# A change to a kernel

A Trainium2 kernel in raw Bass. Each change is traced through the code before it is run; then its result is given, and at the end why.

## The inputs

From the reference program:

~~~python
D_MODEL = 2048
BATCH = 1
SEQ = 256
DEPTH = 1
N_MIXERS = 4
HEAD_DIM = 128
N_HEADS = D_MODEL // HEAD_DIM
Q_BLOCK = 128
EPS = 1e-6
FOX_FGATE_BIAS = 2.0
MLA_Q_RANK = 512
MLA_KV_RANK = 512
MLA_NOPE = 128
MLA_ROPE = 64
MLA_V = 128
ROPE_THETA = 10000.0
SGU_CHUNK = 128
SGU_WIDTH = D_MODEL
SGU_GROUP_DIM = 128
SGU_GROUPS = SGU_WIDTH // SGU_GROUP_DIM
D_FF = 5632
CONV_WIDTH = 3
CHUNK = 64
HG_HEADS = 8
HG_DK = 128
HG_DV = 128
HG_WIDTH = HG_HEADS * HG_DV
AT_HEADS = 16
AT_DH = 64
AT_WIDTH = AT_HEADS * AT_DH
LEFT_CHUNKS = 8
BAND = (LEFT_CHUNKS + 1) * CHUNK
REL_CLIP = 256
N_REL = 2 * REL_CLIP + 1
D_FF_2 = 4 * D_MODEL
N_BRANCH = 2
D_IN = 4 * HG_WIDTH + 3 * AT_WIDTH + N_BRANCH * D_MODEL
SPLIT_POINTS = (HG_WIDTH, 2 * HG_WIDTH, 3 * HG_WIDTH, 4 * HG_WIDTH,
                4 * HG_WIDTH + AT_WIDTH, 4 * HG_WIDTH + 2 * AT_WIDTH, 4 * HG_WIDTH + 3 * AT_WIDTH)
_drawn_inputs = setup_inputs
def setup_inputs(seed=0):
    out = dict(first_inputs(seed))
    for name, value in second_inputs(seed + 1).items():
        if name != "x":
            out[name + "_2"] = value
    return out
def setup_inputs(seed=0):
    import zlib
    import numpy as np
    out = dict(_drawn_inputs(seed))
    spreads = {}
    factors = {'ffn_conv_b': 7.111,
     'hg_norm_w_2': 25.502,
     'rel_bias_2': 24.554,
     'norm_mix_w_2': 6.469,
     'norm_mlp_w_2': 16.437,
     'norm_final_w_2': 7.393}
    for name, (base, spread) in spreads.items():
        noise = np.random.default_rng([zlib.crc32(name.encode()), seed]).standard_normal(out[name].shape)
        drawn = base * np.exp(spread * noise) if base else spread * noise
        out[name] = __import__('jax').numpy.asarray(drawn.astype(out[name].dtype))
    for name, factor in factors.items():
        out[name] = (out[name] * factor).astype(out[name].dtype)
    return out
~~~

## The kernel

This version passes the check below. Parts that the changes do not touch are left out, as marked.

~~~python
from contextlib import ExitStack
import numpy as np
import concourse.bass as bass
from concourse import mybir
ALU = mybir.AluOpType
ACT = mybir.ActivationFunctionType
AX_X, AX_XY = mybir.AxisListType.X, mybir.AxisListType.XY
F32 = mybir.dt.float32
F32R = mybir.dt.float32r
U8 = mybir.dt.uint8
P = 128
T = 256
TT = T // P
D = 2048
KT = D // P
EPS = 1e-6
BIG = 1e30
CW = 512
JT = CW // P
RING = 4
AHEAD = RING - 1
# ... lines 22 to 27 stand in the diff
FFN1 = D_FF // CW
HG_H = 8
HG_W = HG_H * P
AT_H = 16
AT_D = 64
AT_W = AT_H * AT_D
REL = 256
LEVELS = 8
D_FF_2 = 4 * D
FFN2 = D_FF_2 // CW
C_ID, C_CAUSAL, C_BAND, C_END = 0, 128, 384, 640
G_MIX, G_FFN, G_MIX2, G_MLP2, G_FQ, G_FK, G_LB, G_END = 0, 16, 32, 48, 64, 65, 66, 82
def constants():
    r = np.arange(P)
    c = np.zeros((P, C_END), np.float32)
# ... lines 43 to 45 left out
    until = np.zeros((P, 2 * P), np.float32)
    until[:, :P] = r[:, None] <= r[None, :]
    until[:, P:] = 1
    levels = np.zeros((P, LEVELS, P), np.float32)
# ... lines 50 to 57 left out
        self.eng, self.sem, self.base, self.n = eng, sem, 0, 0
# ... lines 59 to 68 left out
def build_program(nc, a, out):
    with ExitStack() as ctx:
        def sb(name, shape, dt=F32):
            return ctx.enter_context(nc.sbuf_tensor(name, shape, dt))
        def sem(name):
            return ctx.enter_context(nc.semaphore(name))
        raw = sb("raw", [P, RING, SLOT_K * CW])
        w_hi = sb("w_hi", [P, RING, SLOT_K * CW], F32R)
        w_lo = sb("w_lo", [P, RING, SLOT_K * CW], F32R)
        A_hi, A_lo = sb("A_hi", [P, KT, T], F32R), sb("A_lo", [P, KT, T], F32R)
        B_hi, B_lo = sb("B_hi", [P, KT, T], F32R), sb("B_lo", [P, KT, T], F32R)
        C_hi, C_lo = sb("C_hi", [P, JT, T], F32R), sb("C_lo", [P, JT, T], F32R)
        resid = sb("resid", [P, TT, D])
        const = sb("const", [P, C_END])
        levels = sb("levels", [P, LEVELS, P], U8)
        gain = sb("gain", [P, G_END])
# ... lines 85 to 87 left out
        junk = sb("junk", [P, CW])
# ... lines 89 to 110 left out
        acc = ctx.enter_context(nc.psum_tensor("acc", [P, 8, CW], F32))
        BK = [(0, 1), (2, 3), (4, 5), (6, 7)]
        D1_BANKS, D1_TURN, D1_LAST = [BK[2], BK[3], BK[2], BK[3]], [BK[0], BK[3], BK[1], BK[0]], [BK[3], BK[0], BK[1], BK[3]]
        D2_BANKS, D2_LAST = [BK[1], BK[2], BK[3], BK[1]], [BK[0], BK[2], BK[3], BK[1]]
        turn_ps = acc[:, 4:6, :].rearrange("p b c -> p (b c)")
        pair3 = acc[:, 6:8, :].rearrange("p b c -> p (b c)")
        landed = [sem(f"landed{i}") for i in range(RING)]
        w_hi_ready, w_lo_ready, slot_done = sem("w_hi_ready"), sem("w_lo_ready"), sem("slot_done")
        x_in = [sem(f"x_in{c}") for c in range(NCH)]
        ident_in, const_in, tab_in, f_kept = sem("ident_in"), sem("const_in"), sem("tab_in"), sem("f_kept")
        x_early, w_early, mix_in, mix_turned = sem("x_early"), sem("w_early"), sem("mix_in"), sem("mix_turned")
        early_turned, early_hi, early_lo = sem("early_turned"), sem("early_hi"), sem("early_lo")
        w0_hi, w0_lo = sem("w0_hi"), sem("w0_lo")
# ... lines 124 to 132 left out
        turned, turn_act, turn_dve = sem("turned"), sem("turn_act"), sem("turn_dve")
# ... lines 134 to 144 left out
            sem("f_log"), sem("log_f"), sem("cum_turned"), sem("cum_kept"))
        qk_block, qk_sent, qk_back, qk_kept = sem("qk_block"), sem("qk_sent"), sem("qk_back"), sem("qk_kept")
        half_block, half_sent, half_back, half_scaled = (
            sem("half_block"), sem("half_sent"), sem("half_back"), sem("half_scaled"))
        cum_out, gate_in, bias_made = sem("cum_out"), [sem(f"gate_in{g}") for g in range(GROUPS)], sem("bias_made")
        scored, masked, exped, probs = sem("scored"), sem("masked"), sem("exped"), sem("probs")
# ... lines 151 to 157 stand in the diff
        hg_sig, gate2_sig = sem("hg_sig"), sem("gate2_sig")
        tile_done, last_added, last_squared = sem("tile_done"), sem("last_added"), sem("last_squared")
        last_rstd, gained, scaled_act, scaled_dve = sem("last_rstd"), sem("gained"), sem("scaled_act"), sem("scaled_dve")
        act_self, dve_self, pool_self = sem("act_self"), sem("dve_self"), sem("pool_self")
        block = ctx.enter_context(nc.Block())
        def rounds(slots):
            assert slots % RING == 0
            return slots // RING
# ... lines 166 to 168 left out
        B3 = rounds(2 * SPC + NCH * JT // SLOT_K)
# ... lines 170 to 174 left out
        B7 = rounds(SPC + NCH * JT // SLOT_K)
# ... lines 176 to 179 left out
        TN_X, TN_RES1, TN_VALUE, TN_DOWN1 = 0, 4, 8, 9
# ... lines 181 to 245 left out
        tabs = unit(8)[:, 0:5 * P].rearrange("p (k c) -> p k c", k=5)
        mix_rows = unit(8)[0:KT, 5 * P:6 * P]
# ... lines 248 to 280 left out
        def in_turn(w):
            return w.rearrange("p (h n) -> p n h", h=2)
        def columns(o):
            return o.rearrange("p (n h) -> p n h", h=2)
# ... lines 285 to 289 left out
        def _(sp):
            x = a["x"].rearrange("b (t p) d -> p (b t) d", p=P)
            def load(R, p, w, row, col, wait=True):
                ring = p % RING
                if wait:
                    sp.wait_ge(w_lo_ready, RING * R + p - AHEAD)
                src = w[row:row + SLOT_K * P, bass.ds(col, CW)].rearrange("(k p) n -> p k n", p=P)
                sp.dma_start(raw[:, ring, :].rearrange("p (k n) -> p k n", k=SLOT_K), src).then_inc(landed[ring], 16)
            def fox_body(R, g, first=False):
# ... lines 299 to 313 stand in the diff
                sp.dma_start(raw[:, 0, 0:CW], a["w1"][0:P, 0:CW]).then_inc(w_early, 16)
                sp.dma_start(raw[:, 0, CW:2 * CW], a["w1"][P:2 * P, 0:CW]).then_inc(landed[0], 16)
                sp.dma_start(resid[:, :, h:CW], x[:, :, h:CW]).then_inc(x_in[0], 16)
            fox_body(R1, 0, first=True)
            with sp.Fori(1, GROUPS) as g:
                fox_body(R1 + F1 * g, g)
            for p, (c, k) in enumerate(OUT1):
                load(R2, p, a["wo1"], k * SLOT_K * P, c * CW)
            def ups1(R, i):
                for k in range(2):
                    for s in range(SPC):
                        load(R, k * SPC + s, a["up1"], s * SLOT_K * P, i * CW + k * D_FF)
            def downs(R, p0, w, i):
                for n in range(NCH):
                    for s in range(JT // SLOT_K):
                        rows = w[bass.ds(i * CW + s * SLOT_K * P, SLOT_K * P), n * CW:(n + 1) * CW]
                        p = p0 + n * (JT // SLOT_K) + s
                        sp.wait_ge(w_lo_ready, RING * R + p - AHEAD)
                        sp.dma_start(raw[:, p % RING, :].rearrange("p (k n) -> p k n", k=SLOT_K),
                                     rows.rearrange("(k p) n -> p k n", p=P)).then_inc(landed[p % RING], 16)
            ups1(R3, 0)
            with sp.Fori(1, FFN1) as i:
# ... lines 336 to 359 left out
            for t in range(TT):
                for n in range(2):
                    for c, scaled in ((n, scaled_act), (2 + n, scaled_dve)):
                        v = slice(c * CW, (c + 1) * CW)
                        sp.wait_ge(scaled, 2 * t + n + 1)
                        sp.dma_start(o[:, t, v], resid[:, t, v]).then_inc(out_sent, 16)
            sp.wait_ge(out_sent, TT * NCH * 16)
        @block.tensor
        def _(pe):
            def gemm(R, p, hi, lo, kp, banks, first, last, late=None, half=None):
                pe.wait_ge(w_lo_ready, RING * R + p + 1)
                ring = p % RING
                for t in range(TT):
                    if late and t == 1:
                        pe.wait_ge(*late)
                    for kk in range(SLOT_K):
                        kt = kp * SLOT_K + kk
                        wh, wl = (in_turn(w[:, ring, kk * CW:(kk + 1) * CW]) for w in (w_hi, w_lo))
# ... lines 378 to 383 left out
                m.then_inc(slot_done, 1)
            def turn(src, n):
                pe.wait_ge(turn_act, n)
                pe.wait_ge(turn_dve, n)
                for j in range(JT):
                    for t in range(TT):
                        m = pe.transpose(turn_ps[:, j * T + t * P:j * T + (t + 1) * P], src(t, j), ident)
                m.then_inc(turned, 1)
            def halves(u):
                return lambda t, j: u[:, t * CW + j * P:t * CW + (j + 1) * P]
            def chunk_of_resid(c):
                return lambda t, j: resid[:, t, c * CW + j * P:c * CW + (j + 1) * P]
            def turn_pair(j0, done):
                for j in (j0, j0 + 1):
                    for t in range(TT):
                        m = pe.transpose(acc[:, 4 + j, t * P:(t + 1) * P], chunk_of_resid(0)(t, j), ident)
                m.then_inc(done, 1)
            def turn_tabs():
                pe.wait_ge(tab_in, 16)
                for k, (rows, col) in enumerate([(G_END, 0)] + [(88, P * (1 + k)) for k in range(4)]):
# ... lines 404 to 445 stand in the diff
                    o = acc[0:2 * FOX_H, 6, 0:T]
                    for kt in range(KT):
                        pe.matmul(o, fw[:, kt, :], A_hi[:, kt, :], start=kt == 0, stop=False)
                        m = pe.matmul(o, fw[:, kt, :], A_lo[:, kt, :], start=False, stop=kt == KT - 1)
                    m.then_inc(f_turned, 1)
                if p == 11:
                    pe.wait_ge(f_kept, 1)
                    for t in range(TT):
                        m = pe.transpose(acc[:, 6, T + 2 * t * FOX_H:T + 2 * (t + 1) * FOX_H],
# ... lines 455 to 458 left out
            def cumulate():
                pe.wait_ge(log_f, 1)
                pe.wait_ge(late_in, 16)
                pe.matmul(acc[0:FOX_H, 7, 0:T], logf[:, 0, :], until, start=True, stop=False)
                pe.matmul(acc[0:FOX_H, 7, P:T], logf[:, 1, :], until[:, 0:P], start=False, stop=True).then_inc(cum_turned, 1)
            def scores(n, q, k):
                pe.wait_ge(masked, n)
                for t in range(TT):
                    o = acc[:, 6, t * P:t * P + (t + 1) * P]
# ... lines 468 to 483 left out
            def fox_step(kind, g, j):
# ... lines 485 to 490 left out
                if kind == "mix":
# ... lines 492 to 495 left out
                    pe.matmul(acc[:, 5, 0:T], v(0, j), pT[:, 0, 0:T], start=True, stop=False)
                    pe.matmul(acc[:, 5, P:T], v(1, j), pT[:, 0, T:T + P], start=False, stop=True).then_inc(mixed, 1)
            def fox_pass(R, g, first=False):
                for p in range(3 * SPC):
# ... lines 500 to 503 left out
                            fox_step(kind, g - 1, j)
                    c, s = divmod(p, SPC)
                    late = None
                    if s == 0 and c == 0 and not first:
                        pe.wait_ge(z1_first, 3 * g)
# ... lines 509 to 516 stand in the diff
            fox_pass(R1 + F1, 1)
            with pe.Fori(2, GROUPS) as g:
                fox_pass(R1 + F1 * g, g)
            for p, (c, k) in enumerate(OUT1):
                for kind, j in fox_steps(p, last=True):
                    fox_step(kind, GROUPS - 1, j)
# ... lines 523 to 533 left out
                gemm(R2, p, B_hi, B_lo, k, BK[c % 2], k == 0, k == SPC - 1, late)
            def ups1(R, i, first=False):
                for p in range(2 * SPC):
                    c, s = divmod(p, SPC)
                    if first:
# ... lines 539 to 543 left out
                        if p in (0, 2, 4, 6):
                            pe.wait_ge(turn_dve, TN_RES1 + p // 2 + 1)
# ... lines 546 to 578 left out
            def level(g, k):
# ... lines 580 to 584 left out
                elif k == 0:
                    pe.wait_ge(turn_dve, tn_hg(g, 1) + 1)
# ... lines 587 to 642 left out
            for p in range(Z2 * SPC):
# ... lines 644 to 658 left out
                if p in (0, 2, 4, 6):
                    pe.wait_ge(turn_dve, TN_DOWN1 + p // 2 + 1)
# ... lines 661 to 664 left out
            for p in range(NCH * SPC):
                n, s = divmod(p, SPC)
                if p == 0:
                    pe.wait_ge(z2_out, Z2 - 1)
                    pe.wait_ge(turn_dve, TN_HG + 6)
# ... lines 670 to 675 left out
            for p in range(NCH * SPC):
# ... lines 677 to 680 left out
                if p in (0, 2, 4, 6):
                    pe.wait_ge(turn_dve, TN_MERGE + p // 2 + 1)
# ... lines 683 to 688 left out
            def ups2(R, i, first=False):
                for p in range(SPC):
                    if first:
# ... lines 692 to 696 left out
                        if p in (0, 2, 4, 6):
                            pe.wait_ge(turn_dve, TN_RES2 + p // 2 + 1)
# ... lines 699 to 712 left out
            def last_downs():
# ... lines 714 to 718 left out
                for t in range(TT):
                    for q in range(H, 2 * NCH):
                        if t == 0:
                            pe.wait_ge(w_lo_ready, RING * (R_END - 2) + q + 1)
                        o, ts = columns(acc[:, D2_LAST[q // 2][t], :]), slice(t * P, (t + 1) * P)
                        for kk in range(SLOT_K):
                            wh, wl = (in_turn(w[:, q % RING, kk * CW:(kk + 1) * CW]) for w in (w_hi, w_lo))
                            kt, last = q % 2 * SLOT_K + kk, q % 2 == 1 and kk == SLOT_K - 1
# ... lines 727 to 733 left out
        def _(act):
            chain = Chain(act, act_self)
            def split(R, p):
                q = p + AHEAD
                act.wait_ge(landed[q % RING], 16 * (R + q // RING + 1))
                if not (isinstance(R, int) and R + q // RING == 0):
                    act.wait_ge(slot_done, RING * R + p)
                act.activation(w_hi[:, q % RING, :], raw[:, q % RING, :], ACT.Copy).then_inc(w_hi_ready, 1)
            def evacuate(dst, banks, scale, after, done, func=ACT.Copy, half=None, first=None, blocks=False):
                for t in range(TT):
                    if half and t == 0:
                        act.wait_ge(*half)
                    elif not half and t == 0 or half and t == 1:
                        act.wait_ge(slot_done, after)
                    if blocks:
                        m = evacuate_blocks(dst, t, banks[t], scale)
                    else:
                        m = act.activation(halved(dst[:, t * CW:(t + 1) * CW]), in_order(acc[:, banks[t], :]), func,
                                           scale=scale[:, t:t + 1])
# ... lines 753 to 760 left out
            def square(k, c):
                act.wait_ge(squares, NCH * k + c)
                for t in range(TT):
                    m = act.activation(junk[:, :], resid[:, t, c * CW:(c + 1) * CW], ACT.Square, scale=D ** -0.5,
                                       accum_out=ssq[:, t * NCH + c:t * NCH + c + 1])
                    if t < TT - 1:
                        chain.link(m)
                m.then_inc(squares, 1)
            def operand(n, hi, kt, g=None):
                act.wait_ge(turned, on_pe(n + 1))
                if g is None:
                    m = act.activation(hi[:, kt:kt + JT, :].rearrange("p k t -> p (k t)"), turn_ps, ACT.Copy)
                else:
                    for j in range(JT):
                        m = act.activation(hi[:, kt + j, :], turn_ps[:, j * T:(j + 1) * T], ACT.Copy,
                                           scale=gain[:, g + kt + j:g + kt + j + 1])
                m.then_inc(turn_act, 1)
            def operand_back(n, src, hi, kt, g=None):
                nth = BY_BLOCK.index(n)
                act.wait_ge(half_back, 64 * (nth + 1))
                if g is not None:
                    for j in range(JT):
                        v = src.rearrange("p (a j e) -> p j a e", a=4, j=JT)[:, j]
                        m = act.activation(v, v, ACT.Copy, scale=gain[:, g + kt + j:g + kt + j + 1])
                    chain.link(m)
                act.activation(in_tokens(hi[:, kt:kt + JT, :]), from_quads(src), ACT.Copy).then_inc(turn_act, 1)
            def softmax(n, buf):
                act.wait_ge(masked, n + 1)
                for t in range(TT):
                    v = prob[:, buf, t * P:t * P + (t + 1) * P]
                    m = act.activation(v, v, ACT.Exp, scale=-1.0, bias=least[:, 2 * buf + t:2 * buf + t + 1],
                                       accum_out=psums[:, 2 * buf + t:2 * buf + t + 1])
                m.then_inc(exped, 1)
            def keep_probs(n, u=0):
                act.wait_ge(probs_turned, n + 1)
                act.wait_ge(mixed, n - u)
                act.activation(pT[:, u, :], acc[:, 7, 0:3 * P], ACT.Copy).then_inc(probs_kept, 1)
# ... lines 798 to 810 stand in the diff
            act.wait_ge(w_early, 16)
            early_split(0).then_inc(w0_hi, 1)
            act.wait_ge(early_turned, 1)
            early_operand(0).then_inc(early_hi, 1)
# ... lines 815 to 827 stand in the diff
                act.activation(conv[:, 0:3, :], acc[:, 6, P:4 * P].rearrange("p (k c) -> p k c", k=3)[:, :, 0:88], ACT.Copy)
# ... lines 829 to 849 stand in the diff
                    act.activation(lb_tmp[:, 0:16], lb_tmp[:, 0:16], ACT.Exp).then_inc(lb_exp, 1)
                if p == 9:
                    act.wait_ge(f_turned, 1)
                    act.activation(f_lin, acc[0:2 * FOX_H, 6, 0:T], ACT.Copy).then_inc(f_kept, 1)
                if p == 12:
                    act.wait_ge(f_z, 1)
                    chain.link(act.activation(f_abs, f_logit, ACT.Abs))
                    chain.link(act.activation(f_abs, f_abs, ACT.Exp, scale=-1.0))
# ... lines 858 to 875 left out
            def fox_step(kind, g, j):
                n = JT * g + j
                if kind == "turn_qk":
# ... lines 879 to 881 left out
                    act.activation(tokens(kT), of_quads(fox_k, j), ACT.Copy,
                                   scale=gain[:, G_FK:G_FK + 1]).then_inc(qk_kept, 1)
# ... lines 884 to 920 left out
            def flatten(n, first=False):
# ... lines 922 to 924 left out
                act.activation(up_f.rearrange("p (m a q) -> p m a q", m=JT * TT, a=4), from_quads(up_t),
                               ACT.Copy).then_inc(up1_flat, 1)
            def conv_tap(i, half, src, dst, done):
                for j in range(JT):
                    col = JT * i + j + half * (D_FF // P)
                    m = act.activation(dst[:, j * T:(j + 1) * T], src[:, j * T:(j + 1) * T], ACT.Identity,
                                       scale=conv[:, 2, bass.ds(col, 1)], bias=conv[:, 3, bass.ds(col, 1)])
# ... lines 932 to 944 left out
            def value_step(k, i, R):
# ... lines 946 to 952 left out
                if k == 5:
                    act.wait_ge(slot_done, RING * R)
                    gated_value(i)
            def gated_value(i, hi=C_hi):
                act.wait_ge(product, i + 1)
                act.activation(hi[:, 0:JT, :].rearrange("p k t -> p (k t)"), u_T, ACT.Copy).then_inc(gated_hi, 1)
            def ups1(R, i, first=False, at=0, last=False):
                for p in range(2 * SPC):
# ... lines 961 to 973 left out
                    if p % SPC == SPC - 1:
# ... lines 975 to 980 left out
                        act.wait_ge(slot_done, RING * R + p + 1)
# ... lines 982 to 996 left out
            for q in range(2 * NCH):
                split(R4 - 4, q)
                gate_step(q + 3, FFN1 - 1)
                if q == 2:
                    act.wait_ge(gated, FFN1 - 1)
                    act.wait_ge(turned, on_pe(TN_VALUE + 1))
# ... lines 1003 to 1011 left out
            def keep_z2(c):
                after = RING * R4 + SPC * (c + 1)
                banks = BK[c % 2]
                if c < 8:
# ... lines 1016 to 1023 left out
                    if k == 3:
                        act.wait_ge(turn_dve, tn_hg(g, 1) + 1)
                        act.wait_ge(z2_out, c + 1)
                        act.activation(unit(14), h_g, ACT.Sigmoid).then_inc(hg_sig, 1)
                elif 8 <= c < 11 or 14 <= c < 17:
# ... lines 1029 to 1034 left out
                    else:
                        act.wait_ge(*((mixed, FOX_H + 8) if g else (turn_dve, tn_hg(1, 1) + 1)))
                        evacuate(v2, banks, rstd, after, z2_out)
                else:
# ... lines 1039 to 1042 left out
                    if c == 13:
                        act.wait_ge(turn_dve, TN_HG + 6)
# ... lines 1045 to 1049 left out
            def at_step(kind, g, j):
                n = FOX_H + 8 * g + j
                pair = FOX_H + 4 * g + j // 2
                if kind == "turn_qk":
# ... lines 1054 to 1057 left out
                    act.activation(tokens(k2T), of_quads(at_k, j // 2), ACT.Copy).then_inc(qk_kept, 1)
# ... lines 1059 to 1064 left out
            for p in range(Z2 * SPC):
# ... lines 1066 to 1071 left out
                if step:
                    g, kind, k = step
                    if kind in ("turn_q", "turn_f"):
                        f = kind == "turn_f"
                        act.wait_ge(half_back, 64 * (BY_BLOCK.index(tn_hg(g, f)) + 1))
                        act.wait_ge(turn_dve, tn_hg(g, f))
# ... lines 1078 to 1080 left out
                        act.activation(as_quads(unit(14)), from_quads(hg_t), ACT.Sigmoid).then_inc(turn_act, 1)
                    if kind == "mix":
                        act.wait_ge(hg_mixed, g + 1)
                        act.wait_ge(hg_gated, g + 1)
                        act.activation(unit(14), pair3, ACT.Square, scale=P ** -0.5).then_inc(hg_square, 1)
# ... lines 1086 to 1114 left out
            def up2_operand(i, hi):
                act.wait_ge(up2_back, 64 * (i + 1))
                act.activation(in_tokens(hi[:, 0:JT, :]), from_quads(block_t), ACT.Copy).then_inc(up2_hi, 1)
            def ups2(R, i, first=False, at=2):
                for p in range(SPC):
# ... lines 1120 to 1126 left out
                    if not first and p == at:
                        act.wait_ge(slot_done, RING * R)
# ... lines 1129 to 1131 left out
                act.wait_ge(slot_done, RING * R + SPC)
# ... lines 1133 to 1168 left out
            for t in range(TT):
# ... lines 1170 to 1173 left out
                for c in range(2):
                    v = resid[:, t, c * CW:(c + 1) * CW]
                    act.activation(v, v, ACT.Copy, scale=rstd[:, t:t + 1]).then_inc(scaled_act, 1)
        @block.vector
        def _(dve):
            chain = Chain(dve, dve_self)
            f32 = lambda ap: ap.bitcast(F32)
            def split(R, p):
                q = p + AHEAD
                dve.wait_ge(w_hi_ready, RING * R + q + 1)
                dve.tensor_tensor(w_lo[:, q % RING, :], raw[:, q % RING, :], f32(w_hi[:, q % RING, :]),
                                  ALU.subtract).then_inc(w_lo_ready, 1)
            def operand(n, hi, lo, kt, g=None):
                dve.wait_ge(turn_act, n + 1)
                if g is None:
                    m = dve.tensor_tensor(flat(lo[:, kt:kt + JT, :]), turn_ps, f32(flat(hi[:, kt:kt + JT, :])), ALU.subtract)
                else:
                    for j in range(JT):
                        m = dve.scalar_tensor_tensor(
                            out=lo[:, kt + j, :], in0=turn_ps[:, j * T:(j + 1) * T],
                            scalar=gain[:, g + kt + j:g + kt + j + 1], in1=f32(hi[:, kt + j, :]),
                            op0=ALU.mult, op1=ALU.subtract)
                m.then_inc(turn_dve, 1)
            def operand_back(n, src, hi, lo, kt):
                dve.wait_ge(turn_act, n + 1)
                dve.tensor_tensor(in_tokens(lo[:, kt:kt + JT, :]), from_quads(src), f32(in_tokens(hi[:, kt:kt + JT, :])),
                                  ALU.subtract).then_inc(turn_dve, 1)
# ... lines 1201 to 1208 left out
            def chunk_of_resid(c):
                return lambda t: resid[:, t, c * CW:(c + 1) * CW]
# ... lines 1211 to 1215 left out
            def add_chunk(c, banks, after, done):
                dve.wait_ge(slot_done, after)
# ... lines 1218 to 1222 left out
            def mask_scores(n, buf, added, bank=6):
                dve.wait_ge(scored, n + 1)
                dve.memset(wait_slot, 0.0)
                for t in range(TT):
                    v = slice(t * P, t * P + (t + 1) * P)
                    m = dve.tensor_tensor_reduce(
                        out=prob[:, buf, v], in0=acc[:, bank, v], in1=added(t),
                        scale=1.0, scalar=3e38, op0=ALU.add, op1=ALU.min,
# ... lines 1231 to 1234 left out
                for t in range(TT):
                    v = prob[:, buf, t * P:t * P + (t + 1) * P]
                    m = dve.tensor_scalar(v, v, precip[:, 2 * buf + t:2 * buf + t + 1], None, ALU.mult)
                m.then_inc(probs, 1)
            def keep_mix(nth, hi, lo):
                dve.wait_ge(mixed_hi, nth + 1)
                dve.tensor_tensor(lo, acc[:, 5, 0:T].unsqueeze(1), f32(hi), ALU.subtract).then_inc(mixed_lo, 1)
            def early_operand(j):
                dve.wait_ge(*((early_hi, j + 1) if j < 3 else (turn_act, 1)))
                return dve.scalar_tensor_tensor(
                    out=A_lo[:, j, :], in0=acc[:, 4 + j, 0:T], scalar=gain[:, G_MIX + j:G_MIX + j + 1],
                    in1=f32(A_hi[:, j, :]), op0=ALU.mult, op1=ALU.subtract)
            def early_split(kk):
# ... lines 1248 to 1266 stand in the diff
                    dve.tensor_tensor(fw_lo, fw_raw.rearrange("p (k n) -> p k n", k=KT), f32(fw_hi),
                                      ALU.subtract).then_inc(f_lo, 1)
                lb0, lb1 = gain[:, G_LB:G_LB + HG_H], gain[:, G_LB + HG_H:G_LB + 2 * HG_H]
                if p == 7:
                    dve.wait_ge(tabs_kept, 1)
                    chain.link(dve.tensor_tensor(lb_tmp[:, 16:24], lb0, lb1, ALU.max))
                    dve.tensor_tensor(lb_tmp[:, 0:8], lb0, lb_tmp[:, 16:24], ALU.subtract)
                    dve.tensor_tensor(lb_tmp[:, 8:16], lb1, lb_tmp[:, 16:24], ALU.subtract).then_inc(lb_shift, 1)
                if p == 9:
# ... lines 1276 to 1278 left out
                    chain.link(dve.tensor_tensor(lbnd, lb_tmp[:, 0:8], lb_tmp[:, 16:24], ALU.mult))
                    chain.link(dve.tensor_scalar(one_lb, lbnd, -1.0, 1.0, ALU.mult, ALU.add))
# ... lines 1281 to 1293 left out
                if p == 13:
                    dve.wait_ge(f_log, 1)
                    dve.scalar_tensor_tensor(out=logf, in0=f_logit.rearrange("p (t h) -> p t h", t=TT), scalar=0.0,
                                             in1=f_abs.rearrange("p (t h) -> p t h", t=TT),
                                             op0=ALU.min, op1=ALU.subtract).then_inc(log_f, 1)
                if p == 2 * SPC:
                    dve.wait_ge(const_in, 16)
                    dve.wait_ge(cum_turned, 1)
                    dve.tensor_copy(cum, acc[0:FOX_H, 7, 0:T]).then_inc(cum_kept, 1)
# ... lines 1303 to 1310 left out
            def head_norm(u, nth):
                dve.wait_ge(head_rstd, nth)
                dve.tensor_tensor(blocked_heads(u), blocked_heads(u),
                                  head_rs.unsqueeze(1).unsqueeze(3).to_broadcast([P, 4, 2 * JT, 32]),
                                  ALU.mult).then_inc(head_normed, 1)
# ... lines 1316 to 1394 left out
            def value_step(k, i):
# ... lines 1396 to 1400 left out
                if k == 4:
                    dve.wait_ge(conv_dve, 2 * i + 2)
                    dve.tensor_tensor(u_T, u_T, g_T, ALU.mult).then_inc(product, 1)
                if k == 5:
                    gated_low(i, C_hi, C_lo)
            def gated_low(i, hi, lo):
                dve.wait_ge(gated_hi, i + 1)
                dve.tensor_tensor(flat(lo[:, 0:JT, :]), u_T, f32(flat(hi[:, 0:JT, :])), ALU.subtract).then_inc(gated, 1)
# ... lines 1409 to 1437 left out
            def last_steps(q):
                gate_step(q + 3, FFN1 - 1)
                if q == 3:
                    dve.wait_ge(turn_act, TN_VALUE + 1)
                    chain.link(conv_taps(FFN1 - 1, 1, 1, turn_ps, u_T))
                    conv_taps(FFN1 - 1, 1, 2, turn_ps, u_T).then_inc(turn_dve, 1)
                if q == 4:
                    dve.wait_ge(turn_dve, TN_VALUE + 1)
                    dve.tensor_tensor(u_T, u_T, g_T, ALU.mult).then_inc(product, 1)
# ... lines 1447 to 1465 left out
            def make_level(g, k):
                h = 1 << (k - 1)
                z = blocks_of(Z[k % 2], h)
                q, kk, r, e = (blocks_of(u, h) for u in (h_q, h_k, run, rest))
# ... lines 1470 to 1472 left out
                dve.tensor_tensor(z[:, :, 1, :], q[:, :, 1, :], r[:, :, 1, :], ALU.mult).then_inc(lv_ready, 1)
                if k < LEVELS:
                    shape = [P, 1024 // (2 * h), h]
                    chain.link(dve.tensor_tensor(e[:, :, 0, :], e[:, :, 0, :], r[:, :, 1, h - 1:h].to_broadcast(shape),
                                                 ALU.mult))
                    chain.link(dve.tensor_tensor(r[:, :, 1, :], r[:, :, 1, :], r[:, :, 0, h - 1:h].to_broadcast(shape),
                                                 ALU.mult))
            def keep_level(g, k):
# ... lines 1481 to 1486 left out
                o = turn_ps if k % 2 == 0 else pair3
# ... lines 1488 to 1491 left out
                                        heads_of(o)).then_inc(lv_kept, 1)
            for p in range(Z2 * SPC):
                split(R4, p)
                if p == 1:
                    operand(TN_DOWN1 + 3, A_hi, A_lo, 3 * JT, G_MIX2)
# ... lines 1497 to 1503 stand in the diff
                    if kind == "turn_q":
                        dve.wait_ge(turn_act, tn_hg(g, 0) + 1)
                        if g:
                            dve.wait_ge(lv_done, LEVELS + 1)
                        dve.tensor_tensor(as_quads(h_q), from_quads(hg_t), as_quads(unit(14)),
                                          ALU.mult).then_inc(turn_dve, 1)
                    if kind == "turn_f":
                        dve.wait_ge(turn_act, tn_hg(g, 1) + 1)
                        for j in range(JT):
                            h = g * JT + j
                            v = slice(j * T, (j + 1) * T)
                            m = dve.tensor_scalar(run[:, v], unit(14)[:, v], one_lb[:, h:h + 1], lbnd[:, h:h + 1],
                                                  ALU.mult, ALU.add)
                        chain.link(m)
                        scale = float(P) ** -0.5
                        dve.tensor_scalar(h_k, run, -scale, scale, ALU.mult, ALU.add).then_inc(turn_dve, 1)
# ... lines 1520 to 1529 left out
                for g, b in enumerate(HG_AT):
                    if p == b + 32:
# ... lines 1532 to 1535 left out
                        dve.tensor_tensor(Z[0], Z[0], h_g, ALU.mult).then_inc(hg_normed, 1)
# ... lines 1537 to 1544 left out
                    if p == 4 * SPC * (g + 1):
                        dve.wait_ge(hg_sig, g + 1)
                        chain.link(dve.tensor_tensor(h_g, h_g, unit(14), ALU.mult))
                        dve.tensor_tensor(heads_of(h_g), heads_of(h_g),
                                          hg_gain[:, :].unsqueeze(1).to_broadcast([P, 2 * JT, P]),
                                          ALU.mult).then_inc(hg_gated, 1)
# ... lines 1551 to 1570 left out
            for p in range(NCH * SPC):
# ... lines 1572 to 1577 left out
                if s % H == H - 1:
                    k = s // H
                    dve.wait_ge(gate2_sig, n + 1)
                    dve.wait_ge(slot_done, RING * R5 + p + 1)
# ... lines 1582 to 1584 left out
                    dve.tensor_tensor((stage_q, stage_k)[k].rearrange("p (t h n) -> p t h n", t=TT, h=2), g3,
                                      acc[:, 2 * k:2 * k + 2, :].rearrange("p t (n h) -> p t h n", h=2),
                                      ALU.mult).then_inc(merge_read, 1)
# ... lines 1588 to 1603 left out
            def up2_operand(i, hi, lo):
                dve.wait_ge(up2_hi, i + 1)
                dve.tensor_tensor(in_tokens(lo[:, 0:JT, :]), from_quads(block_t), f32(in_tokens(hi[:, 0:JT, :])),
                                  ALU.subtract).then_inc(up2_lo, 1)
            def ups2(R, i, first=False, at=2):
# ... lines 1609 to 1618 left out
                dve.tensor_tensor(block_q, block_q, block_q, ALU.mult).then_inc(up2_squared, 1)
# ... lines 1620 to 1632 left out
            def gain_chunk(c):
                dve.wait_ge(squares, NCH * 4 + c + 1)
                v = slice(c * CW, (c + 1) * CW)
                dve.tensor_tensor(resid[:, :, v], resid[:, :, v], gain_out[:, v].unsqueeze(1).to_broadcast([P, TT, CW]),
                                  ALU.mult).then_inc(gained, 1)
            def add_tile(t, c):
                dve.wait_ge(tile_done, 2 * t + c - 1)
                v = halved(resid[:, t, c * CW:(c + 1) * CW])
                dve.tensor_tensor(v, v, in_order(acc[:, D2_LAST[c][t], :]), ALU.add).then_inc(last_added, 1)
            def gain_tile(t):
                dve.wait_ge(last_squared, 2 * t + 1)
                v = slice(2 * CW, 3 * CW)
                dve.tensor_tensor(resid[:, t, v], resid[:, t, v], gain_out[:, v], ALU.mult).then_inc(gained, 1)
            def finish_tile(t):
# ... lines 1647 to 1651 left out
                dve.tensor_scalar(v, v, rstd[:, t:t + 1], None, ALU.mult).then_inc(scaled_dve, 1)
                v = resid[:, t, 3 * CW:4 * CW]
                dve.scalar_tensor_tensor(out=v, in0=v, scalar=rstd[:, t:t + 1], in1=gain_out[:, 3 * CW:4 * CW],
                                         op0=ALU.mult, op1=ALU.mult).then_inc(scaled_dve, 1)
            dve.wait_ge(gain_in, 16)
            for q in range(NCH):
                split(R_END - 2, q)
                if q % 2 == 1:
                    add_chunk(q // 2, D2_LAST[q // 2], RING * (R_END - 2) + q + 1, down2_out)
# ... lines 1661 to 1667 left out
            add_tile(1, 2)
            add_tile(1, 3)
            gain_tile(1)
            finish_tile(1)
        @block.gpsimd
        def _(pool):
# ... lines 1674 to 1681 stand in the diff
                pool.tensor_tensor(out_, mean_t[:, 0:width], nothalf[:, 0:width], ALU.pow).then_inc(done, 1)
            def norm(k):
                pool.wait_ge(sums, k + 1)
                inverse_root(rstd, ssum, TT, rstd_ready)
            def head_norm(nth):
                pool.wait_ge(head_sums, nth + 1)
# ... lines 1688 to 1735 left out
            pool.memset(near, 0.0).then_inc(filled, 1)
# ... lines 1737 to 1787 left out
            for i in range(FFN2):
# ... lines 1789 to 1795 left out
                pool.wait_ge(*((up2_lo, i) if i else (turn_dve, TN_RES2 + 3)))
# ... lines 1797 to 1819 left out
        "rows": np.concatenate([gains, taps, row_tiles("ffn_conv_b", 88)]),
# ... lines 1821 to 1832 left out
~~~

## The check

Each version is built for the chip and then run in the instruction-level simulator with its race detector on. The run must end, and the outputs must be finite and agree with the reference within bounds. A version can fail by a data race, a semaphore race, a deadlock, NaN or inf, wrong values, a read of memory that it has not written, or a refusal by the build. The simulator fills memory that was never written with NaN and refuses most reads of bytes that still belong to an earlier tile.

## Change 1, to the kernel above

~~~diff
--- before.py
+++ after.py
@@ -22,6 +22,7 @@
 SLOT_K = 2
 SPC = KT // SLOT_K
 NCH = D // CW
+ZEROS = 8
 FOX_H = 16
 GROUPS = FOX_H // JT
 D_FF = 5632
@@ -151,7 +152,7 @@
         probs_turned, probs_kept, mixed = sem("probs_turned"), sem("probs_kept"), sem("mixed")
         mixed_hi, mixed_lo = sem("mixed_hi"), sem("mixed_lo")
         gate_sig, gated = sem("gate_sig"), sem("gated")
-        filled = sem("filled")
+        filled, zeros = sem("filled"), sem("zeros")
         lv_ready, lv_done, lv_kept = sem("lv_ready"), sem("lv_done"), sem("lv_kept")
         hg_mixed, hg_square, hg_sums, hg_rstd, hg_normed = (
             sem("hg_mixed"), sem("hg_square"), sem("hg_sums"), sem("hg_rstd"), sem("hg_normed"))
@@ -299,15 +300,20 @@
                 for k in range(3):
                     for s in range(SPC):
                         p = k * SPC + s
-                        if first and p == 0:
-                            first_loads()
-                            continue
-                        if first and p < NCH:
-                            load(R, p, a["w1"], s * SLOT_K * P, g * CW + k * D, wait=False)
-                            c = slice(p * CW, (p + 1) * CW)
-                            sp.dma_start(resid[:, :, c], x[:, :, c]).then_inc(x_in[p], 16)
+                        if first and p < RING:
+                            if p == 0:
+                                first_loads()
+                            else:
+                                load(R, p, a["w1"], s * SLOT_K * P, g * CW + k * D, wait=False)
+                            if p in (1, 3):
+                                x_chunk((p + 1) // 2)
                             continue
                         load(R, p, a["w1"], s * SLOT_K * P, g * CW + k * D)
+                        if first and p == RING:
+                            x_chunk(3)
+            def x_chunk(n):
+                c = slice(n * CW, (n + 1) * CW)
+                sp.dma_start(resid[:, :, c], x[:, :, c]).then_inc(x_in[n], 16)
             def first_loads():
                 h = CW // 2
                 sp.dma_start(resid[:, :, 0:h], x[:, :, 0:h]).then_inc(x_early, 16)
@@ -404,42 +410,64 @@
                     m = pe.transpose(acc[:, 6 + k // 4, (col % CW):(col % CW) + rows], tabs[0:rows, k, :],
                                      ident[0:rows, 0:rows])
                 m.then_inc(tabs_turned, 1)
+            def wait_high(kt):
+                c, j = divmod(kt, JT)
+                pe.wait_ge(*((turn_act, c + 1) if j == JT - 1 else (early_hi, (JT - 1) * c + j + 1)))
+            def wait_low(kt):
+                c, j = divmod(kt, JT)
+                pe.wait_ge(*((turn_dve, c + 1) if j == JT - 1 else (early_lo, (JT - 1) * c + j + 1)))
+            def early_products(x, w, p, kk, start=False):
+                kt = p * SLOT_K + kk
+                for t in range(TT):
+                    m = pe.matmul(columns(acc[:, BK[0][t], :]), x[:, kt, t * P:(t + 1) * P],
+                                  in_turn(w[:, p % RING, kk * CW:(kk + 1) * CW]), start=start, stop=False)
+                return m
             def gemm_first():
+                wait_high(0)
+                pe.wait_ge(w0_hi, 1)
+                early_products(A_hi, w_hi, 0, 0, start=True)
+                pe.wait_ge(x_in[0], 16)
+                turn_pair(2, turned)
+                pe.wait_ge(w0_lo, 1)
+                early_products(A_hi, w_lo, 0, 0)
+                wait_low(0)
+                early_products(A_lo, w_hi, 0, 0)
+                wait_high(1)
+                pe.wait_ge(w_hi_ready, 1)
+                early_products(A_hi, w_hi, 0, 1)
+                wait_low(1)
+                early_products(A_lo, w_hi, 0, 1)
+                pe.wait_ge(w_lo_ready, 1)
+                early_products(A_hi, w_lo, 0, 1).then_inc(slot_done, 1)
+            def gemm_early(p, chunk=None):
+                pe.wait_ge(w_hi_ready, p + 1)
                 for kk in range(SLOT_K):
-                    pe.wait_ge(early_hi, kk + 1)
-                    pe.wait_ge((w0_hi, w_hi_ready)[kk], 1)
-                    wh, wl = (in_turn(w[:, 0, kk * CW:(kk + 1) * CW]) for w in (w_hi, w_lo))
-                    o = [columns(acc[:, b, :]) for b in BK[0]]
-                    for t in range(TT):
-                        pe.matmul(o[t], A_hi[:, kk, t * P:(t + 1) * P], wh, start=kk == 0, stop=False)
-                    pe.wait_ge((w0_lo, w_lo_ready)[kk], 1)
-                    for t in range(TT):
-                        pe.matmul(o[t], A_hi[:, kk, t * P:(t + 1) * P], wl, start=False, stop=False)
-                    pe.wait_ge(early_lo, kk + 1)
-                    for t in range(TT):
-                        m = pe.matmul(o[t], A_lo[:, kk, t * P:(t + 1) * P], wh, start=False, stop=False)
-                    if kk == 0:
-                        pe.wait_ge(x_in[0], 16)
-                        turn_pair(2, turned)
+                    wait_high(p * SLOT_K + kk)
+                    early_products(A_hi, w_hi, p, kk)
+                if chunk:
+                    pe.wait_ge(x_in[chunk], 16)
+                    turn(chunk_of_resid(chunk), TN_X + chunk)
+                for kk in range(SLOT_K):
+                    wait_low(p * SLOT_K + kk)
+                    early_products(A_lo, w_hi, p, kk)
+                pe.wait_ge(w_lo_ready, p + 1)
+                for kk in range(SLOT_K):
+                    m = early_products(A_hi, w_lo, p, kk)
                 m.then_inc(slot_done, 1)
+            pe.wait_ge(zeros, 1)
+            for _ in range(ZEROS):
+                pe.matmul(acc[:, 7, 0:P], junk[:, 0:P], junk[:, 0:P], start=True, stop=True)
             pe.wait_ge(ident_in, 16)
+            pe.wait_ge(x_early, 16)
+            turn_pair(0, early_turned)
             pe.wait_ge(mix_in, 16)
             pe.transpose(acc[:, 3, 0:KT], mix_rows, ident[0:KT, 0:KT]).then_inc(mix_turned, 1)
             def first_steps(p):
-                if p == 0:
-                    pe.wait_ge(x_early, 16)
-                    turn_pair(0, early_turned)
-                if p == 1:
-                    pe.wait_ge(turn_dve, TN_X + 1)
-                if p in (1, 2, 3):
-                    pe.wait_ge(x_in[p], 16)
-                    turn(chunk_of_resid(p), TN_X + p)
-                if p in (2, 4):
-                    pe.wait_ge(turn_dve, TN_X + 1 + p // 2)
-                if p == 4:
+                if p == 6:
+                    wait_low(2 * p + 1)
                     turn_tabs()
-                if p == 6:
-                    pe.wait_ge(turn_dve, NCH)
+                if p == 7:
+                    wait_low(2 * p + 1)
                 if p == 9:
                     pe.wait_ge(f_lo, 1)
                     pe.wait_ge(tabs_kept, 1)
@@ -509,8 +537,11 @@
                         late = z1_out, 3 * g
                     if s == 0 and c == 2:
                         pe.wait_ge(z1_out, 3 * g + 1)
-                    if first and p == 0:
-                        gemm_first()
+                    if first and p <= 5:
+                        if p == 0:
+                            gemm_first()
+                        else:
+                            gemm_early(p, {1: 1, 3: 2, 5: 3}.get(p))
                         continue
                     gemm(R, p, A_hi, A_lo, s, BK[c % 2], s == 0, s == SPC - 1, late, z1_half if s == SPC - 1 else None)
             fox_pass(R1, 0, first=True)
@@ -798,13 +829,20 @@
             def keep_mix(n, nth, dst):
                 act.wait_ge(mixed, n + 1)
                 act.activation(dst, acc[:, 5, 0:T].unsqueeze(1), ACT.Copy).then_inc(mixed_hi, 1)
+            act.dma_start(mix_rows, a["rows"][0:KT, :]).then_inc(mix_in, 16)
             act.dma_start(ident, a["const"][:, C_ID:C_ID + P]).then_inc(ident_in, 16)
-            act.dma_start(mix_rows, a["rows"][0:KT, :]).then_inc(mix_in, 16)
             act.wait_ge(mix_turned, 1)
             chain.link(act.activation(gain[:, G_MIX:G_MIX + KT], acc[:, 3, 0:KT], ACT.Copy))
             def early_operand(j):
                 return act.activation(A_hi[:, j, :], acc[:, 4 + j, 0:T], ACT.Copy,
                                       scale=gain[:, G_MIX + j:G_MIX + j + 1])
+            def x_operand(c):
+                act.wait_ge(turned, c + 1)
+                for j in range(JT):
+                    kt = c * JT + j
+                    act.activation(A_hi[:, kt, :], turn_ps[:, j * T:(j + 1) * T], ACT.Copy,
+                                   scale=gain[:, G_MIX + kt:G_MIX + kt + 1]).then_inc(
+                                       turn_act if j == JT - 1 else early_hi, 1)
             def early_split(kk):
                 v = slice(kk * CW, (kk + 1) * CW)
                 return act.activation(w_hi[:, 0, v], raw[:, 0, v], ACT.Copy)
@@ -815,13 +853,13 @@
             early_operand(1).then_inc(early_hi, 1)
             act.wait_ge(landed[0], 16)
             early_split(1).then_inc(w_hi_ready, 1)
-            act.dma_start(tabs[0:88, :, :], a["rows"].rearrange("(k r) c -> r k c", k=5)).then_inc(tab_in, 16)
             act.wait_ge(turned, 1)
             early_operand(2).then_inc(early_hi, 1)
             early_operand(3).then_inc(turn_act, 1)
             split(0, 1 - AHEAD)
             split(0, 2 - AHEAD)
-            operand(TN_X + 1, A_hi, JT, G_MIX)
+            x_operand(1)
+            act.dma_start(tabs[0:88, :, :], a["rows"].rearrange("(k r) c -> r k c", k=5)).then_inc(tab_in, 16)
             def keep_tabs():
                 act.wait_ge(tabs_turned, 1)
                 act.activation(gain[:, KT:G_END], acc[:, 6, KT:G_END], ACT.Copy)
@@ -829,21 +867,22 @@
                 chain.link(act.activation(conv[:, 3, :], acc[:, 7, 0:88], ACT.Copy))
                 act.activation(fq_scale, gain[:, G_FQ:G_FQ + 1], ACT.Copy, scale=-float(P) ** -0.5).then_inc(tabs_kept, 1)
             def first_steps(p):
-                if p in (0, 1):
-                    operand(TN_X + 2 + p, A_hi, (2 + p) * JT, G_MIX)
+                if p in (1, 3):
+                    x_operand(2 + p // 2)
                 if p == 2:
-                    act.wait_ge(filled, 3)
-                if 2 <= p <= 5:
-                    square(0, p - 2)
-                if p == 2:
+                    act.wait_ge(zeros, 1)
+                if p in (2, 4, 5, 6):
+                    square(0, max(p - 3, 0))
+                if p == 4:
                     act.dma_start(f_bias, a["b_f"].partition_broadcast(P)).then_inc(f_in, 16)
                     act.dma_start(fw_raw.rearrange("p (k n) -> p k n", k=KT),
                                   a["w1"][:, 3 * D:3 * D + FOX_H].rearrange("(k p) n -> p k n", p=P)).then_inc(f_in, 16)
-                if p == 4:
-                    keep_tabs()
                 if p == 6:
                     act.wait_ge(f_in, 32)
                     act.activation(fw_hi, fw_raw.rearrange("p (k n) -> p k n", k=KT), ACT.Copy).then_inc(f_hi, 1)
+                    keep_tabs()
+                if p == 7:
+                    act.wait_ge(filled, 2)
                     act.wait_ge(rstd_ready, 1)
                 if p == 8:
                     act.wait_ge(lb_shift, 1)
@@ -1248,19 +1287,28 @@
                 v = slice(kk * CW, (kk + 1) * CW)
                 dve.wait_ge((w0_hi, w_hi_ready)[kk], 1)
                 return dve.tensor_tensor(w_lo[:, 0, v], raw[:, 0, v], f32(w_hi[:, 0, v]), ALU.subtract)
+            def x_operand(c):
+                for j in range(JT):
+                    kt = c * JT + j
+                    dve.wait_ge(*((turn_act, c + 1) if j == JT - 1 else (early_hi, (JT - 1) * c + j + 1)))
+                    dve.scalar_tensor_tensor(
+                        out=A_lo[:, kt, :], in0=turn_ps[:, j * T:(j + 1) * T], scalar=gain[:, G_MIX + kt:G_MIX + kt + 1],
+                        in1=f32(A_hi[:, kt, :]), op0=ALU.mult, op1=ALU.subtract).then_inc(
+                            turn_dve if j == JT - 1 else early_lo, 1)
+            dve.memset(junk[:, :], 0.0).then_inc(zeros, 1)
             early_split(0).then_inc(w0_lo, 1)
             early_operand(0).then_inc(early_lo, 1)
             early_operand(1).then_inc(early_lo, 1)
             early_split(1).then_inc(w_lo_ready, 1)
-            early_operand(2)
+            early_operand(2).then_inc(early_lo, 1)
             early_operand(3).then_inc(turn_dve, 1)
             split(0, 1 - AHEAD)
             split(0, 2 - AHEAD)
-            operand(TN_X + 1, A_hi, A_lo, JT, G_MIX)
+            x_operand(1)
             def first_steps(p):
-                if p in (0, 1):
-                    operand(TN_X + 2 + p, A_hi, A_lo, (2 + p) * JT, G_MIX)
-                if p == 5:
+                if p in (1, 3):
+                    x_operand(2 + p // 2)
+                if p == 6:
                     sum_squares(0)
                 if p == 6:
                     dve.wait_ge(f_hi, 1)
@@ -1497,7 +1545,7 @@
                     sum_squares(2)
                     dve.wait_ge(hg_gain_in, 16)
                     dve.wait_ge(levels_made, 1)
-                    dve.wait_ge(filled, 5)
+                    dve.wait_ge(filled, 4)
                 step = hg_step(p)
                 if step:
                     g, kind, k = step
@@ -1674,8 +1722,6 @@
             chain = Chain(pool, pool_self)
             pool.memset(nothalf, -0.5).then_inc(filled, 1)
             pool.memset(eps, EPS).then_inc(filled, 1)
-            pool.memset(junk[:, :], 0.0).then_inc(filled, 1)
-            pool.wait_ge(filled, 3)
             pool.memset(final_ssq[:, :, NCH:NCH + 1], EPS).then_inc(filled, 1)
             def inverse_root(out_, mean, width, done):
                 chain.link(pool.tensor_tensor(mean_t[:, 0:width], mean, eps[:, 0:width], ALU.add))
~~~

### Trace

1. The hunks, in order.
 - `ZEROS = 8`.
 - New semaphore `zeros`.
 - SP: x chunks 1 to 3 are issued after loads 1, 3 and 4; buffers `resid`, `x_in`.
 - PE: `wait_high`, `wait_low`, `early_products`, a new `gemm_first`, `gemm_early`, eight matmuls of `junk` into bank 7, and `turn_pair(0, ...)` moved up. Banks 0, 1, 4 to 7; semaphores `early_hi`, `early_lo`, `turn_act`, `turn_dve`, `slot_done`.
 - `fox_pass`: slots 0 to 5 take the early path.
 - ACT: DMA order, `x_operand`, `tabs` DMA later, steps p = 1 to 7 moved, `filled, 3` replaced by `zeros, 1` and `filled, 2`.
 - DVE: memset of `junk`, `x_operand`, moved steps, `filled` 5 becomes 4.
 - Pool: the memset of `junk` and `pool.wait_ge(filled, 3)` are removed.

2. Counts of `early_hi` and `early_lo`. ACT increments `early_hi` for j = 0, 1, 2 of each chunk and `turn_act` for j = 3. After chunk 0 it is 3, after chunk 1 it is 6, after chunk 3 it is 12. `wait_high(13)` would ask for 3*3+1+1 = 11, the j = 1 increment of chunk 3. DVE now also increments on `early_operand(2).then_inc(early_lo, 1)`, so `early_lo` has the same numbering. Each semaphore has one incrementing engine. The counts close.

3. Can the pipeline of slots lock up?
 - PE slot 0 ends with `slot_done` 1 after `w_lo_ready` 1. Slot 1 needs `w_hi_ready` 2 and turns chunk 1, needing `turn_act` 1 and `turn_dve` 1 from the early operands.
 - Slots 2 and 3 use kt 4 to 7, chunk 1. Slot 3 needs `w_hi_ready` 4, made by ACT's `split` at p = 0. It turns chunk 2, so `turned` is 3, which ACT's p = 1 awaits.
 - Slot 4 needs `w_hi_ready` 5 (ACT p = 1, before `x_operand(2)`). Slot 5 needs 6 (ACT p = 2, `slot_done` 2) and turns chunk 3. ACT p = 3 awaits `turned` 4 after `slot_done` 3, already given.
 - SP issues chunk 3 after load 4, which waits only for `w_lo_ready` 1.
 - Slot 6 waits `early_lo` 11, slot 7 `turn_dve` 4, both from DVE p = 3. No cycle appears.

4. `junk`. DVE writes it and raises `zeros`; PE reads it after `pe.wait_ge(zeros, 1)`. ACT's `square(0, 0)` overwrites it at p = 2, after `x_operand(2)` saw `turned` 3, an increment of a later PE instruction; the Trainium skill's TensorE page says matmuls start and complete in program order. The read-then-write closes. Bank 7 is then rewritten by `turn_pair(2, turned)` on the same engine. An F32 matmul operand is legal, as with `until`.

5. Squares and tabs. `max(p - 3, 0)` for p = 2, 4, 5, 6 gives chunks 0, 1, 2, 3, each behind a `turned` that followed its `x_in`. `keep_tabs` at ACT p = 6 needs `tabs_turned`, raised by PE before slot 6. DVE p = 7 needs `tabs_kept` later. These close.

6. PSUM banks in `x_operand`. `turn_ps` is banks 4 and 5, with T = 256 columns per j, so j = 0, 1 share bank 4 and j = 2, 3 share bank 5. ACT raises `early_hi` after j = 0 and goes straight on to read j = 1 in bank 4. DVE, woken by `early_hi` 4 in chunk 1, reads j = 0 in bank 4. Does any wait keep the two apart? ACT waits on nothing between its j's, and DVE waits only for its own j. Formerly `dve.wait_ge(turn_act, n + 1)` held DVE until ACT had read all four. The early operands used `acc[:, 4 + j, ...]`, one bank each, so their overlap was harmless. The skill's PSUM page says any two engines on one bank and quadrant collide, ScalarE read with VectorE read included, even at disjoint columns. Both cover all 128 partitions, and each access is some hundreds of nanoseconds long, so the overlap recurs for j = 0/1 and for j = 2/3 of chunks 1, 2 and 3. Whether the simulator reports read against read is not shown.

7. The removed Pool wait. `nothalf` and `eps` are written by Pool memsets. `pool.wait_ge(filled, 3)` stood behind them, and `inverse_root` reads `eps` in `mean_t = mean + eps` and `nothalf` in the `pow`. What orders those reads now? `norm(0)` waits `sums` 1, which comes from DVE's `sum_squares(0)`, behind ACT's `squares`; neither ACT before p = 7 nor DVE at p = 6 waits on `filled`. ACT's new `act.wait_ge(filled, 2)` stands beside `rstd_ready`, and so comes after the sums that wake the first `norm`. The sums path therefore carries no order from the memsets.

8. Is program order on Pool enough? Inside `inverse_root` the add is linked with `chain.link` before the `pow` reads `mean_t`, on the same partitions, so this kernel treats same-engine write-then-read as needing a wait. On the chip each Q7 core would read partitions it wrote itself, so stale data is less likely there. Lines 1688 to 1735 are left out and could hold a Pool wait or link before the first `norm`; on the printed lines the order for `eps` is missing.

9. `filled` counts. Now `nothalf`, `eps`, `final_ssq` and `near` give 4, matching DVE's `filled, 4`. This closes.

10. Weighing. Values, counts and progress hold. Two accesses lack order: the ACT and DVE reads of one PSUM bank in `x_operand`, which overlap on any natural schedule, and the Pool read of `eps` after the wait was dropped. Both belong to the same class. The first is met earliest, in chunk 1; the second is the likelier report if the detector ignores reads against reads. The forecast is a data race, with doubt over the left-out Pool lines and over read-against-read conflicts.

Verdict before the run: it fails with a data race (chance of passing: 36 in 100).

### Result

The version failed with a data race.

~~~text
PsumBankConflict: PSUM bank conflict (core 0): DVE READ(acc) and the earlier Activation READ(acc) both use PSUM bank 4, partitions 0-31, and nothing orders them: the earlier instruction is Activation instruction #13 and engine DVE is only synchronized with Activation instructions through #12.
Prior Instruction I-8737 : ACT Activation out=[dt.float32r@A_hi_set+1280:[[4096, 128], [1, 256]]] in=[dt.float32@acc_set+2304:[[4096, 128], [1, 256]], 0, dt.float32@gain_set+5:[[82, 128], [1, 1]], 0] func=ActivationFunctionType.Copy  update:S[early_hi]++1
Current Instruction I-11550 : DVE TensorScalarPtr wait:S[early_hi]>=4 out=[dt.float32r@A_lo_set+1024:[[4096, 128], [1, 256]]] in=[dt.float32@acc_set+2048:[[4096, 128], [1, 256]], dt.float32@gain_set+4:[[82, 128], [1, 1]], dt.float32@A_hi_set+1024:[[4096, 128], [1, 256]]] op0=AluOpType.mult reverse0=False op1=AluOpType.subtract reverse1=False apply_transpose=False is_tensor_scalar_addr=False is_scalar_tensor_tensor=True is_tensor_tensor_scan=False negate_second_output=False  update:S[early_lo]++1
~~~

## Trying a fix

Step 6 found it: DVE I-11550, released by `early_hi` 4, reads chunk 1's j = 0 in bank 4 beside ACT I-8737, its j = 1 read. DVE must wait for ACT's last read of each bank. Steps 7 and 8 name Pool's missing `filled` order, restored too.

~~~diff
--- before.py
+++ after.py
@@ -1291,5 +1291,5 @@
                 for j in range(JT):
                     kt = c * JT + j
-                    dve.wait_ge(*((turn_act, c + 1) if j == JT - 1 else (early_hi, (JT - 1) * c + j + 1)))
+                    dve.wait_ge(*((turn_act, c + 1) if j >= 2 else (early_hi, (JT - 1) * c + 2)))
                     dve.scalar_tensor_tensor(
                         out=A_lo[:, kt, :], in0=turn_ps[:, j * T:(j + 1) * T], scalar=gain[:, G_MIX + kt:G_MIX + kt + 1],
@@ -1723,4 +1723,5 @@
             pool.memset(nothalf, -0.5).then_inc(filled, 1)
             pool.memset(eps, EPS).then_inc(filled, 1)
+            pool.wait_ge(filled, 2)
             pool.memset(final_ssq[:, :, NCH:NCH + 1], EPS).then_inc(filled, 1)
             def inverse_root(out_, mean, width, done):
~~~

DVE's bank 4 reads now follow ACT's j = 1, its bank 5 reads ACT's j = 3; the next chunk's transposes still await both engines. ACT waits for nothing of DVE's inside a chunk, so no cycle arises, and no count changes. Pool's wait asks only for its own two memsets, before any root reads them. The remaining risk is a fault in left-out lines, hidden by the early stop. Chance of passing: 80 in 100.

The patched version passed the check.

The run confirms that the patched version has no data race that the check reports; it was not run on a chip. The `x_operand` hunk cures the fault. It gives up DVE's j = 0 read beside ACT's j = 1, and j = 2 beside j = 3, but DVE may still read bank 4 while ACT reads bank 5. The `pool.wait_ge(filled, 2)` hunk was not tested alone, so its need is not proven.

## Why change 1 failed

The rule comes from the message and the Trainium skill's PSUM page alike: two engines must not touch one PSUM bank in the same 32 partitions unordered, even when both only read. Before the change, `dve.wait_ge(turn_act, n + 1)` in `operand` held DVE until ACT had read all four blocks.

On the chip the results would be at risk wherever the two reads overlap in time: that page measured ScalarE reads overlapping VectorE reads on one bank and quadrant as raising `PSUM_COLLISION`, with mostly wrong data.

The trace in hindsight. Step 6 decided it, with the bank and the blocks. The failing run settles its doubt, "Whether the simulator reports read against read is not shown": it does. Step 6's second pair, j = 2/3 in bank 5, is not named by the message, but the patched version covers it with the `turn_act` wait at j = 2. The second gap, in steps 7 and 8, was not run by itself, so whether it is a fault is not shown: the patched version has `pool.wait_ge(filled, 2)` before the first reads, so it no longer has that gap. Step 8 left open what the left-out Pool lines hold, and its remark on Q7 cores rests on operand start partitions that are not printed. Step 3 also leaned on unprinted placement of the `split` calls.

To carry over. When one wait for a whole PSUM tile becomes a wait per block, work out each block's bank. Check that every access which the releasing engine can still make beside the woken engine's access is in another bank or in another group of 32 partitions, or that a wait orders the two. A read against a read counts.
